# A change to a kernel

A Trainium2 kernel in Tile. Each change is traced through the code before it is run; then its result is given, and at the end why.

## The inputs

From the reference program:

~~~python
D_MODEL = 1024
BATCH = 1
SEQ = 2048
DEPTH = 1
D_INNER = D_MODEL
HEAD_DIM = 64
N_HEADS = D_INNER // HEAD_DIM
N_MIXERS = 2
GRID_W = 64
NA_ROWS = 8
NA_COLS = 16
NA_QBLOCK = 16
NA_KBLOCK = NA_QBLOCK + NA_COLS
DIL_PAIRS = ((128, 1), (512, 4), (2048, 16))
N_DIL_GROUPS = len(DIL_PAIRS)
RMS_EPS = 1e-6
NEG_INF = -1e30
kernel_name = "hybrid_natten_dilated_encoder"
_drawn_inputs = setup_inputs
def setup_inputs(seed: int = 0) -> dict:
    key = jax.random.key(seed)
    ks = jax.random.split(key, 10)
    f32 = jnp.float32
    n_in_a = 4 * D_INNER
    n_in_b = (3 * N_DIL_GROUPS + 1) * D_INNER
    return {
        "x": jax.random.normal(ks[0], (BATCH, SEQ, D_MODEL), f32),
        "norm_0": 1.0 + 0.02 * jax.random.normal(ks[1], (D_MODEL,), f32),
        "w_in_0": jax.random.normal(ks[2], (D_MODEL, n_in_a), f32) * D_MODEL ** -0.5,
        "rpb_0": 0.02 * jax.random.normal(ks[3], (N_HEADS, 2 * NA_ROWS - 1, 2 * NA_COLS - 1), f32),
        "w_out_0": jax.random.normal(ks[4], (D_INNER, D_MODEL), f32) * D_INNER ** -0.5,
        "norm_1": 1.0 + 0.02 * jax.random.normal(ks[5], (D_MODEL,), f32),
        "w_in_1": jax.random.normal(ks[6], (D_MODEL, n_in_b), f32) * D_MODEL ** -0.5,
        "w_out_1": jax.random.normal(ks[7], (D_INNER, D_MODEL), f32) * D_INNER ** -0.5,
        "norm_f": 1.0 + 0.02 * jax.random.normal(ks[8], (D_MODEL,), f32),
    }
def setup_inputs(seed=0):
    import zlib
    import numpy as np
    out = dict(_drawn_inputs(seed))
    spreads = {}
    factors = {'norm_0': 8.0, 'rpb_0': 24.106, 'norm_f': 8.985}
    for name, (base, spread) in spreads.items():
        noise = np.random.default_rng([zlib.crc32(name.encode()), seed]).standard_normal(out[name].shape)
        drawn = base * np.exp(spread * noise) if base else spread * noise
        out[name] = __import__('jax').numpy.asarray(drawn.astype(out[name].dtype))
    for name, factor in factors.items():
        out[name] = (out[name] * factor).astype(out[name].dtype)
    return out
~~~

## The kernel

This version passes the check below. Parts that the changes do not touch are left out, as marked.

~~~python
from contextlib import ExitStack
import numpy as np
import concourse.bass as bass
import concourse.tile as tile
from concourse import mybir
from concourse._compat import with_exitstack
from concourse.masks import make_identity
F32 = mybir.dt.float32
F32R = mybir.dt.float32r
BF16 = mybir.dt.bfloat16
I32 = mybir.dt.int32
AF = mybir.ActivationFunctionType
OP = mybir.AluOpType
PSUM = bass.MemoryType.PSUM
DRAM = bass.MemoryType.DRAM
S, D, H, HD = 2048, 1024, 16, 64
ROWS, GW, KH, KW = 32, 64, 8, 16
NK = D // 128
NU = 4 * D // 256
NP = H // 2
EPS = 1e-6
NEG = -1e30
RES_BUFS, RES_EARLY = 3, 1
KEY_ROWS = [(0, 11), (4, 19), (12, 27), (20, 32)]
HALF_KEYS = [((0, 8), (0, 11)), ((4, 15), (8, 19)), ((12, 23), (16, 27)), ((20, 31), (24, 32))]
TABLES = [(0, 0, 8), (4, 0, 11), (28, 24, 32)]
HALF_TABLE = [(0, 1), (1, 1), (1, 1), (1, 2)]
TAB_N = [(k1 - k0) * 24 for _, k0, k1 in TABLES]
FOURS = [(0, 1, 6, 7), (2, 3, 4, 5)]
EDGE = 8
# ... lines 31 to 48 left out
def build(ctx, tc, x, xr, xt, wg, tab, w_out, n0, nf, out):
    nc = tc.nc
    ctx.enter_context(tc.manual_schedule())
    dram = ctx.enter_context(tc.tile_pool(name="dram", bufs=1, space=DRAM))
# ... lines 53 to 56 left out
    ogd = [dram.tile([128, 4, NP, 128], F32, name=f"ogd{T}") for T in range(4)]
# ... lines 58 to 62 left out
    wp = pool("wp", 8)
    raw = pool("raw", 6)
    kp = pool("kp", 2)
    qp = pool("qp", 2)
    vp = pool("vp", 2)
# ... lines 68 to 73 left out
    sp = pool("sp", 2)
    xp = pool("xp", 8)
    mkp = pool("mkp", 1)
    pt = pool("pt", 1)
    emp = pool("emp", 2)
    ep = pool("ep", 2)
    def sixths():
        t = pt([128, 3072], F32R, "sixths")
        return [t[:, i * 512:i * 512 + 512] for i in range(6)]
    lp = pool("lp", 1)
    ev = pool("ev", 8)
    rbp = pool("rbp", 3)
    tiny = ctx.enter_context(tc.tile_pool(name="tiny", bufs=6))
    banks = ctx.enter_context(tc.tile_pool(name="banks", bufs=8, space=PSUM))
    def bank(n, name):
        return banks.tile([128, n], F32, name=name, tag="bank")
# ... lines 90 to 92 left out
    for _ in range(8):
# ... lines 94 to 109 left out
        for _ in range(3):
# ... lines 111 to 116 left out
    woh, wol = {}, {}
# ... lines 118 to 146 left out
        nc.scalar.activation(tile_, tile_, AF.Square, accum_out=rows[c][:, i:i + 1])
# ... lines 148 to 181 left out
    WV = KINDS["v"] + 2, 1
    items = [("w", (WV[0] + a, 1), b) for b in range(4) for a in range(2)]
# ... lines 184 to 197 left out
        for _ in range(n):
# ... lines 199 to 209 left out
        while it in items[state["used"]:]:
# ... lines 211 to 218 left out
    def store(key, lag, f):
        n = len(later)
        while n and later[n - 1][0] > clock[0] + lag:
            n -= 1
        later.insert(n, (clock[0] + lag, key, f))
    def due(n):
        clock[0] += n
        while later and later[0][0] <= clock[0]:
            later.pop(0)[2]()
    written = set()
    def must(*keys):
        assert all(k in written for k in keys), keys
        for n in range(len(later) - 1, -1, -1):
            if later[n][1] in keys:
                for _ in range(n + 1):
                    later.pop(0)[2]()
                break
# ... lines 236 to 239 left out
    def give(kind, hp, c, t, bank_=False):
        while sum(e[1][0] in "kqg" for e in later) > 1:
# ... lines 242 to 244 left out
        to, at = (lambda o: lay(kind, o), of(kind, t)) if bank_ else (lambda o: o, t)
# ... lines 246 to 257 left out
        nc.scalar.activation(v, p, AF.Copy, scale=rth[:, t:t + 1] if t < 8 else 0.5)
# ... lines 259 to 262 left out
    uses = {1: ("A11", "B11"), 2: ("A12", "B21"), 3: ("S4", "B22"), 4: ("A22", "T4"),
            5: ("S1", "T1"), 6: ("S2", "T2"), 7: ("S3", "T3")}
    quarter = {"A11": 0, "A12": 1, "A21": 2, "A22": 3}
    def seven_products(us, c0, X1, also):
        seq = [(n, P) for n in range(len(us)) for P in order7]
        last = len(us) - 1
        A, F, B, U = {}, {}, {}, {}
# ... lines 270 to 284 left out
        def product(n, P):
# ... lines 286 to 290 left out
            for k in range(4):
                c = slice(k * 128, k * 128 + 128)
                for m in range(3):
                    nc.tensor.matmul(B[n, P], t[:, int(m == 2), c], x[k][int(m == 1)],
                                     start=P in (1, 6, 5) and k == 0 and m == 0, stop=k == 3 and m == 2,
                                     skip_group_check=True)
# ... lines 297 to 301 left out
        def add(n, i, P):
# ... lines 303 to 358 left out
    def load_x(c0, f, k, to, cols=slice(0, 512)):
# ... lines 360 to 363 left out
    def split_to(h, l, t, scale):
        if scale is None:
            nc.scalar.activation(h, t, AF.Copy)
            nc.vector.tensor_tensor(l, t, h.bitcast(F32), OP.subtract)
        else:
            nc.scalar.activation(h, t, AF.Copy, scale=scale)
            nc.vector.scalar_tensor_tensor(l, t, scale, h.bitcast(F32), op0=OP.mult, op1=OP.subtract)
# ... lines 371 to 391 left out
    ps = {}
    def values_of(X1, u, ts, ks):
# ... lines 394 to 396 left out
        for k in ks:
            x = X1["B%d%d" % (k // 4 + 1, ts[0] // 4 % 2 + 1)][k % 4]
            h, l = W[u, k // 2][0][:, k % 2], W[u, k // 2][1][:, k % 2]
            for m, (a, b) in enumerate(((x[0], h), (x[0], l), (x[1], h))):
                for t in ts:
                    o = slice(t % 4 * 128, t % 4 * 128 + 128)
                    nc.tensor.matmul(ps[t], a[:, o], b, start=k == 0 and m == 0, stop=k == NK - 1 and m == 2)
                    due(1)
    def fours(p, n, dt):
        t = p([128, n * 512], dt, "four")
        return [t[:, i * 512:i * 512 + 512] for i in range(n)]
    def places_of(slots):
        for a in slots:
            yield from fours(*a, F32R) if isinstance(a, tuple) else [a]
# ... lines 411 to 413 left out
    def stage_one():
        us = [("k", j) for j in range(4)] + [(k, j) for j in range(4) for k in "qg"]
        X1 = {f: [(xs([128, 512], F32R, "h"), xs([128, 512], F32R, "l")) for _ in range(4)]
              for f in ("B12", "B11", "B21", "B22")}
        spot = mkp([128, 3, 512], F32, "spot")
        land = {f: [p([128, 512], F32, "land") for _ in range(4)] for f, p in (("x22", xp), ("x11", vh))}
        land["x12"] = fours(kp, 2, F32)
        land["x12"] += fours(kp, 2, F32)
        sixth = sixths()
        land["x21"] = [spot[:, k] for k in range(3)] + [lp([128, 512], F32, "land")]
        row_at = fours(emp, 4, F32) + fours(emp, 4, F32)
        slots = places_of([(emp, 4)] * 2 + [(sp, 1)] * 2 + sixth[:2] + [(vh, 1)] * 4 + sixth[2:] + [(kp, 2)] * 2)
        def load(f, k):
            load_x(0, f, k, land[f][k])
        def split(f, t, k, scale=None):
            if f == "T1":
                X1.setdefault(f, []).append((xs([128, 512], F32R, "h"), xs([128, 512], F32R, "l")))
            elif f[0] == "T":
                X1.setdefault(f, []).append((next(slots), next(slots)))
            split_to(*X1[f][k], t, scale and gain(scale, k))
        rows_in = {}
        def load_rows(*hs):
            for t, j in hs:
                rows_in[t, j] = row_at.pop(0)
                nc.sync.dma_start(rows_in[t, j], xr[t * 128:t * 128 + 128, 512 * j:512 * j + 512])
        def square_rows(*hs):
            for t, j in hs:
                row_at.append(rows_in.pop((t, j)))
                square(t, j, row_at[-1])
        def also(n, i):
# ... lines 444 to 447 left out
            if m < 8 and i == 2:
                more_rows[m] = xp([128, 512], F32, "row"), xp([128, 512], F32, "row")
                for j in range(2):
                    nc.sync.dma_start(more_rows[m][j], xr[(8 + m) * 128:(9 + m) * 128, 512 * j:512 * j + 512])
            if m < 8 and i == 6:
                for j, t in enumerate(more_rows.pop(m)):
# ... lines 454 to 460 left out
            if (n, i) == (-3, 5):
                spot2 = mkp([128, 3, 512], F32, "spot")
                L2["x11"] = [spot2[:, k] for k in range(3)] + [lp([128, 512], F32, "land")]
                for k in range(4):
                    load_x(2, "x11", k, L2["x11"][k])
            if (n, i) == (-2, 2):
                L2["x21"] = [xp([128, 512], F32, "land") for _ in range(4)]
# ... lines 468 to 474 left out
            if n == 0:
                if i == 0:
                    for a, b in ((0, 0), (1, 0), (0, 1)):
                        load_v0(0, a, b)
                    X2["B11"] = [(xs([128, 512], F32R, "h"), xs([128, 512], F32R, "l")) for _ in range(4)]
                    for k in (0, 1):
                        split_to(*X2["B11"][k], L2["x11"][k], None)
                elif i == 1:
                    for a, b in ((1, 1), (0, 2), (1, 2)):
                        load_v0(0, a, b)
                    for k in (2, 3):
                        split_to(*X2["B11"][k], L2["x11"][k], None)
                    split_v(0, 0, 0)
                    split_v(0, 1, 0)
                elif i == 2:
                    X2["B21"] = [(xs([128, 512], F32R, "h"), xs([128, 512], F32R, "l")) for _ in range(4)]
                    split_v(0, 0, 1)
                elif i == 3:
                    split_v(0, 1, 1)
                    L2["x12"] = [vh([128, 512], F32, "land") for _ in range(4)]
# ... lines 495 to 498 left out
                elif i in (4, 5):
                    for k in (0, 1) if i == 4 else (2, 3):
                        split_to(*X2["B21"][k], L2["x21"][k], None)
# ... lines 502 to 507 left out
        parts_ = slice(0, 256), slice(256, 512)
        load_v0(0, 0, 0, cols=parts_[0], by=nc.scalar)
        load_x(0, "x11", 0, land["x11"][0], parts_[0])
        nc.scalar.activation(onesr, ones, AF.Copy)
# ... lines 512 to 516 left out
        for b in (1, 2, 3):
            for j in range(2):
                for a in range(2):
                    if b == 1:
                        load_v0(0, a, b, cols=parts_[j])
                    elif j == 0:
                        load_v0(0, a, b, ev([128, 512], F32, "raw") if b == 3 else None)
# ... lines 524 to 530 left out
        for k in range(NK):
            if k == 0:
                for h in range(2):
                    if h == 0:
                        split_v(0, 1, 0, (0,), nc.vector)
                    split_to(*(t[:, parts_[h]] for t in X1["B11"][0]), land["x11"][0][:, parts_[h]], gain("x11", 0))
# ... lines 537 to 540 left out
            elif k == 1:
                split_v(0, 0, 0, (1,))
                split_v(0, 1, 0, (1,))
            elif k % 2 == 0:
# ... lines 545 to 547 left out
            split("B" + f[1:], land[f][k % 4], k % 4, f)
            values_of(X1, 0, (0, 1, 2, 3), (k,))
        for k in range(4):
            split("B12", land["x12"][k], k, "x12")
# ... lines 552 to 556 left out
        for k in range(4):
            split("B22", land["x22"][k], k, "x22")
# ... lines 559 to 562 left out
        for t in range(4):
            evac_v(0, t, ps[t])
        square_rows(*halves_of(1)[:4])
        load_rows(*halves_of(1)[4:])
        for a, b in ((0, 2), (1, 2), (0, 3), (1, 3)):
            load_v0(1, a, b, ev([128, 512], F32, "raw") if b == 3 else None)
        for b in range(4):
            values_of(X1, 0, (6, 7), (2 * b, 2 * b + 1))
            if b == 0:
# ... lines 572 to 575 left out
                for t in (4, 5):
                    evac_v(0, t, ps[t])
# ... lines 578 to 580 left out
        for k in range(4):
            y = ev([128, 512], F32, "y")
            a, b, c = land["x11"][k], land["x12"][k], land["x22"][k]
            nc.scalar.activation(y, b, AF.Copy, scale=gain("x12", k))
            nc.vector.tensor_tensor(b, b, a, OP.subtract)
            nc.vector.scalar_tensor_tensor(c, c, gain("x22", k), y, op0=OP.mult, op1=OP.subtract)
            nc.vector.scalar_tensor_tensor(a, a, gain("x11", k), c, op0=OP.mult, op1=OP.add)
        for t in (6, 7):
            evac_v(0, t, ps[t])
        def tile_v(t, *do):
            values_of(X1, 1, (t,), range(NK))
            for f in do:
                f()
        def t4():
            for k in range(4):
                d = land["x21"][k]
                nc.vector.scalar_tensor_tensor(d, d, gain("x21", k), land["x11"][k], op0=OP.mult, op1=OP.subtract)
# ... lines 598 to 601 left out
        def t1(*ks):
            return lambda: [split("T1", land["x12"][k], k, "x11") for k in ks]
        v = lambda t: lambda: evac_v(1, t, ps[t])
        tile_v(4, some("T2", "x11", 0, 1, 2, 3))
        tile_v(5, v(4), t4, slot(-9), some("T3", "x22", 0, 1))
        tile_v(6, v(5), some("T3", "x22", 2, 3), slot(-8, -7))
        tile_v(7, v(6), lambda: diagonal(0), some("T4", "x21", 0), slot(-6))
        tile_v(0, v(7), lambda: spread_rstd(0), some("T4", "x21", 1), lambda: diagonal(1))
        tile_v(1, v(0), lambda: spread_rstd(1), t1(0, 1, 2))
        tile_v(2, v(1), t1(3), some("T4", "x21", 2, 3))
# ... lines 612 to 623 left out
    def stage_two():
        x12, x11, x21 = L2["x12"], L2["x11"], L2["x21"]
        x22 = [xp([128, 512], F32, "land") for _ in range(4)]
        sixth = sixths()
        for k in range(4):
            load_x(2, "x22", k, x22[k])
        slots = {"T2": places_of([(emp, 4)] + [(kp, 2)] * 2),
                 "T3": places_of([(sp, 1)] * 2 + sixth),
                 "T4": places_of([(vh, 1)] * 4 + [(emp, 4)])}
        def also(n, i):
            if then:
                then.pop(0)()
            if (n, i) == (-1, 5):
                again = mkp([128, 3, 512], F32, "again")
                L2["x12"] = [again[:, k] for k in range(3)] + [lp([128, 512], F32, "again")]
                for k in range(4):
                    load_x(2, "x12", k, L2["x12"][k])
            if n == 0:
# ... lines 642 to 649 left out
                if i == 4:
                    consume(1)
                    X2["B12"] = [(xs([128, 512], F32R, "h"), xs([128, 512], F32R, "l")) for _ in range(4)]
                if i in (4, 5):
                    for k in (0, 1) if i == 4 else (2, 3):
                        split_to(*X2["B12"][k], L2["x12"][k], None)
# ... lines 656 to 658 left out
        def pair(u, ts, *do):
            for b in range(4):
                values_of(X2, u, ts, (2 * b, 2 * b + 1))
# ... lines 662 to 665 left out
        def block(f, x, *ks):
            def g():
                if f not in X2:
                    X2[f] = [(xs([128, 512], F32R, "h"), xs([128, 512], F32R, "l")) for _ in range(4)]
                for k in ks:
                    normed(f, 3, k, x[k])
                    split_to(*X2[f][k], x[k], None)
# ... lines 673 to 677 left out
        def v(u, *ts):
            return lambda: [evac_v(u, t, ps[t]) for t in ts]
        def t123(*ks):
            def g():
                for k in ks:
                    a, b, c = x11[k], x12[k], x22[k]
                    e = nc.gpsimd if k == 3 else nc.vector
                    e.tensor_tensor(c, c, b, OP.subtract)
                    e.tensor_tensor(b, b, a, OP.subtract)
                    e.tensor_tensor(a, a, c, OP.add)
            return g
        def t4(*ks):
            def g():
                for k in ks:
                    nc.gpsimd.tensor_tensor(x21[k], x21[k], x11[k], OP.subtract)
            return g
        def form(f, x, *ks):
            def g():
                for k in ks:
                    h, l = next(slots[f]), next(slots[f])
                    X2.setdefault(f, []).append((h, l))
                    split_to(h, l, x[k], None)
            return g
        def t1(*ks):
            def g():
                for k in ks:
                    split_to(*X2["B12"][k], x12[k], None)
                X2["T1"] = X2["B12"]
            return g
        pair(0, (8, 9), both(w(0, 3), lambda: spread_rstd(3)), block("B12", x12, 0, 1), block("B12", x12, 2, 3),
             block("B22", x22, 0, 1))
        pair(0, (10, 11), both(v(0, 8, 9), block("B22", x22, 2, 3)), both(t123(0), t123(3)), t123(1), t123(2))
        pair(0, (12, 13), v(0, 10, 11), form("T3", x22, 0, 1), both(form("T3", x22, 2, 3), lambda: ahead(-9, -1)),
             form("T2", x11, 0, 1))
        pair(0, (14, 15), both(v(0, 12, 13), form("T2", x11, 2, 3), lambda: ahead(-8, -1)), lambda: ahead(-7, -1),
             both(lambda: ahead(-6, -1), lambda: ahead(-5), t1(0, 1)), both(lambda: ahead(-4), lambda: ahead(-3), lambda: ahead(-2)))
        ahead(-1)
        then = [both(v(0, 14, 15), t1(2, 3)), both(t4(0, 1, 2, 3), form("T4", x21, 0)), form("T4", x21, 1, 2), form("T4", x21, 3)]
        run()
        for k in range(NK):
            for c in (2, 3):
                hh[k, c], hl[k, c] = X2["B%d%d" % (k // 4 + 1, c - 1)][k % 4]
    def values_left():
        for t in range(8, 16):
            c, o = t // 4, slice(t % 4 * 128, t % 4 * 128 + 128)
            p = bank(512, "pv")
# ... lines 724 to 727 left out
            for k in range(NK):
# ... lines 729 to 735 left out
                for m, (x_, w_) in enumerate(((hh[k, c], h), (hh[k, c], l), (hl[k, c], h))):
                    nc.tensor.matmul(p, x_[:, o], w_, start=k == 0 and m == 0, stop=k == NK - 1 and m == 2)
# ... lines 738 to 741 left out
    KT, VT, QT, EM, SG = {}, {}, {}, {}, {}
    LAST, stored_at = {}, {}
    order = [(p, T) for T in range(4) for p in range(NP)]
    pairs = [(p, T, (h, h + 1)) for p, T in order for h in (0, 2)]
    N = len(pairs)
    lastp = {T: p for p, T in order}
    def slot(T, p):
        return 7 if p == lastp[T] else p - (p > lastp[T])
    def load_k(p, T):
        r0, r1 = KEY_ROWS[T]
        must(*[("k", p, c) for c in range(r0 // 8, (r1 + 7) // 8)])
        def keys():
            KT[p, T] = t = kp([128, 1024], F32, "kt")
            n0, n1 = max(r0 * GW - EDGE, 0), min(r1 * GW + EDGE, S)
# ... lines 756 to 762 left out
    def load_q(p, T):
        must(("q", p, T))
        def queries():
            QT[p, T] = t = qp([128, 512], F32, "qt")
            nc.sync.dma_start(t, qd[p][:, T * 512:T * 512 + 512])
        return queries
    def load_v(p, T):
        r0, r1 = KEY_ROWS[T]
        must(*[("v", p // 4, t) for t in range(r0 // 2, (r1 + 1) // 2)])
        rows = vd[p // 4][p % 4].rearrange("(k s) d -> k s d", s=8)[8 * r0:8 * r1]
        VT[p, T] = t = vp([128, 1024], F32, "vt").rearrange("p (s d) -> p s d", s=8)
        nc.sync.dma_start(t[:8 * (r1 - r0)], rows)
    def load_sg(p, T):
        must(("g", p, T))
        SG[p, T] = sp([128, 512], F32, "sgt")
        nc.sync.dma_start(SG[p, T], sgd[p][:, T * 512:T * 512 + 512])
    def load_tab(p, T):
        def table():
            used = sorted(set(HALF_TABLE[T]))
            at = 4 * sum(TAB_N[:used[0]])
            w = 4 * sum(TAB_N[u] for u in used)
            t = emp([128, 1824], F32, "em")[:, :w]
# ... lines 785 to 789 left out
            nc.sync.dma_start(t, tab[p, :, at:at + w])
        return table
    X, PT, O, ST = {}, {}, {}, {}
    XF, kept = {}, {}
    def room(T, C, s):
        a, k = C // 2, 8 * (KEY_ROWS[T][1] - KEY_ROWS[T][0])
        k0, k1 = (8 * (r - KEY_ROWS[T][0]) for r in HALF_KEYS[T][a])
        if (C, s) not in kept:
            kept[C, s] = [xp([128, 512], F32, f"x{s}"), None]
# ... lines 799 to 807 left out
    def scores(i, between=None):
        p, T, cs = pairs[i]
        kt, qt = KT[p, T], QT[p, T]
        got = []
        for C in cs:
# ... lines 813 to 815 left out
            pst = [bank(24 * r, f"s{s}") for s in range(2)]
            for h, b in enumerate(FOURS[C % 2]):
                at = EDGE + (b - 1) * 8 + (k0 - KEY_ROWS[T][0]) * GW
                for s in range(2):
                    e = slice(s * 64, s * 64 + 64)
                    q = b * 64 + a * 32
                    keys = kt[e, at:at + r * GW].rearrange("p (r c) -> p r c", c=GW)[:, :, :24]
                    nc.tensor.matmul(pst[s][h * 32:h * 32 + 32], qt[e, q:q + 32],
                                     keys.rearrange("p r (s c) -> p s r c", c=8), start=True, stop=True)
            got.append((C, pst))
        ST[i] = st = tiny.tile([128, 12], F32, name="st")
        for j, (C, pst) in enumerate(got):
            X[i, C], XF[i, C] = zip(*[room(T, C, s) for s in range(2)])
            for s in range(2):
                o = 2 * j + s
                ps, em = (v.rearrange("p (s k) -> p s k", s=3) for v in (pst[s], EM[p, T, HALF_TABLE[T][C // 2], C % 2, s]))
                nc.vector.tensor_tensor_reduce(X[i, C][s], ps, em, -1.0, 1e38, OP.add, OP.min, st[:, o:o + 1])
            if between and j == 0:
                between()
            for s in range(2):
                o = 2 * j + s
                nc.scalar.activation(X[i, C][s], X[i, C][s], AF.Exp, bias=st[:, o:o + 1], scale=-1.0,
                                     accum_out=st[:, 4 + o:5 + o])
    def normalise(i):
        st = ST.pop(i)
        nc.vector.reciprocal(st[:, 8:12], st[:, 4:8])
        for j, C in enumerate(pairs[i][2]):
            for s in range(2):
                o = 8 + 2 * j + s
                nc.gpsimd.tensor_scalar(X[i, C][s], X[i, C][s], st[:, o:o + 1], 1.0, op0=OP.mult, op1=OP.mult)
    def turns(m):
        p, T = order[m]
        k = 8 * (KEY_ROWS[T][1] - KEY_ROWS[T][0])
        PT[m] = t = pt([128, 3072], F32, "pta")
        to = t.rearrange("p (s j h c q) -> p s j h c q", s=2, j=3, c=4, h=2)
        for j in range(3):
            b = [bank(512, f"ph{h}") for h in range(2)]
            at = [x.rearrange("p (s c q) -> p s c q", s=2, c=4) for x in b]
            cs = [[c for c in range(4) if 0 <= 4 * h + c - 1 + j < 8] for h in range(2)]
            for s in range(2):
                for C in range(4):
                    for h in range(2):
                        q = slice(64 * h, 64 * h + 64)
                        g = 2 * (C % 2 != h)
                        to_ = at[h][:k, s, g:g + 2, C // 2 * 32:C // 2 * 32 + 32]
                        nc.tensor.transpose(to_, XF[2 * m + C // 2, C][s][q, j * k:j * k + k], ident[q, q])
            for h in range(2):
                c = slice(cs[h][0], cs[h][-1] + 1)
                (nc.vector.tensor_copy if h else lambda o, i_: nc.scalar.activation(o, i_, AF.Copy))(
                    to[:k, :, 2 - j, h, c], at[h][:k, :, c])
    def values(m):
        p, T = order[m]
        k = 8 * (KEY_ROWS[T][1] - KEY_ROWS[T][0])
        o = bank(512, "o")
        vt = VT.pop((p, T))
        t = PT.pop(m).rearrange("p (s b q) -> p s b q", s=2, q=64)
        for C in range(4):
            X.pop((2 * m + C // 2, C))
            XF.pop((2 * m + C // 2, C))
        for strip in range(8):
            g0, g1 = max(strip - 1, 0), min(strip + 1, 7)
            b = 9 * g0 + 8 * (1 - strip)
            for s in range(2):
                nc.tensor.matmul(o[s * 64:s * 64 + 64, g0 * 64:g1 * 64 + 64].rearrange("d (g q) -> d g q", q=64),
                                 vt[:k, strip, s * 64:s * 64 + 64], t[:k, s, b:b + 9 * (g1 - g0) + 1:9],
                                 start=strip == 0, stop=strip == 7, skip_group_check=True)
        og = ev([128, 512], F32, "og")
        nc.vector.tensor_tensor(og, o, SG.pop((p, T)), OP.mult)
        def keep():
            nc.sync.dma_start(ogd[T][:, :, slot(T, p)], og.rearrange("p (i q) -> p i q", i=4))
            written.add(("og", p, T))
            stored_at[p, T] = clock[0]
        def direct():
            t = lp([128, 512], F32R, "last")
# ... lines 890 to 896 stand in the diff
    def late_loads():
        for j in range(2):
            nc.sync.dma_start(accs[j], bass.AP(tensor=nf.tensor, offset=nf.offset + 512 * j,
                                               ap=[[0, 128], [1, 512]]))
# ... lines 901 to 907 stand in the diff
    def og_ready(n):
        T = n // 4
        return all(("og", p, T) in written and clock[0] - stored_at[p, T] >= (12 if T else 5) for p in range(NP)
                   if slot(T, p) < parts(n))
    def whole(n):
        return parts(n) == NK or n // 4 in LAST
    def load_og(n):
        T, i = divmod(n, 4)
        must(*[("og", p, T) for p in range(NP) if slot(T, p) < parts(n)])
        if n == 1:
            G[n] = [ep([128, 4, 128], F32, "ograw") for _ in range(2)]
            for j, t in enumerate(G[n]):
                w = min(4 * j + 4, parts(n)) - 4 * j
                nc.sync.dma_start(t[:, :w], ogd[T][:, i, 4 * j:4 * j + w])
            return
        t = (wp if n else mkp)([128, NK, 128], F32, "ograw")
        G[n] = [t[:, :4], t[:, 4:]]
        nc.sync.dma_start(t[:, :parts(n)], ogd[T][:, i, :parts(n)])
    def load_res(n, j):
        RES[n, j] = rbp([128, 512], F32, "xr")
        nc.sync.dma_start(RES[n, j], x[n * 128:n * 128 + 128, 512 * j:512 * j + 512])
    def split_og(n):
        t = G[n]
        state["event"] = clock[0]
        h, l = wp([128, NK, 128], F32R, "gh"), wp([128, NK, 128], F32R, "gl")
        for j in range(2):
            s = slice(4 * j, min(4 * j + 4, parts(n)))
            r = t[j][:, :s.stop - s.start]
            nc.scalar.activation(h[:, s], r, AF.Copy)
            nc.vector.tensor_tensor(l[:, s], r, h[:, s].bitcast(F32), OP.subtract)
        G[n] = [(h[:, i], l[:, i]) for i in range(parts(n))]
        if parts(n) < NK:
            q = slice(n % 4 * 128, n % 4 * 128 + 128)
            G[n].append((LAST[n // 4][0][:, q], LAST[n // 4][1][:, q]))
    squared = [0]
    def add_rows(n, j, ps):
        xr = RES.pop((n, j))
        state["event"] = clock[0]
        if j == 0:
# ... lines 947 to 968 stand in the diff
            squared[0] += 1
        store(("y", n, j), 5, square)
    def finish(n):
# ... lines 972 to 994 stand in the diff
            store(("y", n), 44, send)
        else:
            roots.append((clock[0] + 8, n, root, scale, send))
    roots = []
    ended = [False]
    def run_roots():
        while roots and (roots[0][0] <= clock[0] or ended[0]):
            _, n, root, scale, send = roots.pop(0)
            root()
            store(("y", n), 6, scale)
            store(("y", n), 24, send)
    turns_ = [(0, 0), (1, 0), (2, 0), (0, 1), (1, 1), (2, 1)] + [(n, j) for n in range(3, tiles) for j in range(2)]
    place = {}
    for k, (n, j) in enumerate(turns_):
        place.setdefault(n, k)
    ready = dict(loaded=0, split=0, res=RES_EARLY)
    late["loaded_at"] = {}
    def more_og():
        n = ready["loaded"]
        load_og(n)
        late["loaded_at"][n] = now()
# ... lines 1016 to 1021 left out
    def split_rows():
        n = ready["split"]
        if n < ready["loaded"] and "turn" in ready and place[n] <= ready["turn"] + (1 if split_run[0] == runs[0] else 3) and now() - late["loaded_at"][n] >= 40 and whole(n) \
                and sum(1 if len(g) == 2 else 2 for g in G.values()) <= 6:
# ... lines 1026 to 1029 left out
    def outputs():
        loaded_at = late["loaded_at"]
# ... lines 1032 to 1034 left out
        def ahead(k, i=0):
            n = ready["loaded"]
            if n < tiles and place[n] <= k + 4 and og_ready(n):
                more_og()
            if ready["res"] < min(squared[0] + RES_BUFS, k + 3, len(turns_)):
# ... lines 1040 to 1045 left out
        for k, (n, j) in enumerate(turns_):
            while n >= ready["loaded"]:
# ... lines 1048 to 1050 left out
            while n >= ready["split"]:
                while not whole(ready["split"]):
                    yield None
                split_og(ready["split"])
                ready["split"] += 1
            p = bank(512, "po")
            who = {slot(n // 4, q): q for q in range(NP)}
            for i in range(NK):
                gh, gl = G[n][i]
                q = who[i]
                while (q, j) not in woh:
                    consume(1, True)
                if k < 6 and i % 2 == 0:
                    consume(1)
                nc.tensor.matmul(p, gh, woh[q, j], start=(i == 0), stop=False)
                yield 1
                nc.tensor.matmul(p, gl, woh[q, j], start=False, stop=False)
                yield 1
                nc.tensor.matmul(p, gh, wol[q, j], start=False, stop=(i == NK - 1))
                yield 1
                ahead(k, i)
            while k >= ready["res"]:
                more_rows()
            add_rows(n, j, p)
# ... lines 1075 to 1080 stand in the diff
    first = 14
# ... lines 1082 to 1091 stand in the diff
        while credit[0] > 0 or credit[0] > -calm_debt and clock[0] - state["event"] < calm:
            if alive[0]:
                got = next(fill, None)
                if got is None:
                    alive[0] = False
                    continue
            else:
                got = next(outs, None)
                if got is None:
                    due(max(credit[0], 0.0))
# ... lines 1102 to 1107 stand in the diff
            store(("load",), lag + k * step, f)
    def all_loads():
        while any(e[1][0] == "load" for e in later):
            later.pop(0)[2]()
    def begin(m):
        all_loads()
        if m >= 1:
            later_loads([lambda: load_sg(*order[m - 1])], 1, 0)
        if m < cycles:
            later_loads([lambda: load_v(*order[m])], 4, 0)
        if m + 1 < cycles:
            p, T = order[m + 1]
            later_loads([load_tab(p, T)], 12, 0)
            later_loads([load_k(p, T)], 14, 0)
    def middle(m):
        if m + 1 < cycles:
            later_loads([load_q(*order[m + 1])], 1, 0)
    stage_one()
    stage_two()
    attending[0] = True
    nc.scalar.preload_act_table_set("natural_log_exp_and_others")
    for m in range(cycles + 1):
        a = amount[m] - 6
        begin(m)
        feed(6)
        if m:
            normalise(2 * m - 1)
        run_roots()
        middle(m)
        if m:
            for k in range(4):
                if not split_rows() and k % 2:
                    consume(1, turn=True)
                feed(a * (0.17, 0.17, 0.17, 0.19)[k])
        else:
            feed(a * 0.7)
# ... lines 1144 to 1150 stand in the diff
            scores(2 * m)
            if m == 0:
                for _ in range(2):
                    consume(1, turn=True)
                    feed(first / 2)
            scores(2 * m + 1, lambda: normalise(2 * m))
        if m:
            values(m - 1)
# ... lines 1159 to 1167 stand in the diff
    x = np.asarray(inputs["x"]).reshape(S, D)
    xp = x.reshape(4, 8, 8, 8, D).transpose(0, 2, 1, 3, 4).reshape(S, D)
    xc = x.reshape(ROWS, 8, 8, D).transpose(0, 2, 1, 3).reshape(S, D)
    w = np.asarray(inputs["w_in_0"]).reshape(NK, 128, NU, 256).transpose(2, 1, 0, 3)
    wg = np.array([w[u] if KINDS["v"] <= u < KINDS["g"] else w[u].reshape(128, NK, 2, 128).transpose(0, 2, 1, 3).reshape(128, NK, 256)
                   for u in range(NU)]).reshape(NU, 128, 2 * D)
    arrays = {
        "x": np.ascontiguousarray(xp),
        "xr": np.ascontiguousarray(xc),
        "xt": np.ascontiguousarray(xc.T),
        "wg": np.ascontiguousarray(wg),
        "tab": np.ascontiguousarray(bias_tables(np.asarray(inputs["rpb_0"]))),
        "w_out": np.ascontiguousarray(np.asarray(inputs["w_out_0"])),
        "n0": np.ascontiguousarray(np.asarray(inputs["norm_0"]).reshape(NK, 128).T),
        "nf": np.ascontiguousarray(np.asarray(inputs["norm_f"])),
    }
    nc = _bacc.Bacc("TRN2", target_bir_lowering=False, num_devices=1, dynamic_dma_scratch_size=2048)
    args = [nc.dram_tensor(f"in_{n}_dram", a.shape, mybir.dt.from_np(a.dtype), kind="ExternalInput").ap()
            for n, a in arrays.items()]
    args.append(nc.dram_tensor("out_0_dram", (S, D), F32, kind="ExternalOutput").ap())
    with tile.TileContext(nc) as tc:
        build(tc, *args)
    r = _run(nc, [{f"in_{n}_dram": a for n, a in arrays.items()}], core_ids=[0])
    y = r.results[0]["out_0_dram"].reshape(4, 8, 8, 8, D).transpose(0, 2, 1, 3, 4)
    return np.ascontiguousarray(y).reshape(1, S, D)
~~~

## The check

Each version is built for the chip and then run in the instruction-level simulator with its race detector on. The run must end, and the outputs must be finite and agree with the reference within bounds. A version can fail by a data race, a semaphore race, a deadlock, NaN or inf, wrong values, a read of memory that it has not written, or a refusal by the build. The simulator fills memory that was never written with NaN and refuses most reads of bytes that still belong to an earlier tile. Tile gives a tile its slot at its first write; tiles of one tag take their slots in the order in which the code first writes them, while other ready work may be reordered; a deadlock over slots is found when the kernel is built.

## Change 1, to the kernel above

~~~diff
--- before.py
+++ after.py
@@ -890,7 +890,7 @@
             LAST[T] = h, l = t[:, :256], t[:, 256:]
             nc.scalar.activation(h, og[:, :256], AF.Copy)
             nc.vector.tensor_tensor(l, og[:, :256], h.bitcast(F32), OP.subtract)
-        if p == lastp[T]:
+        if T < 2 and p == lastp[T]:
             store(("last", T), 2, direct)
         store(("og", p, T), 4, keep)
     late = {}
@@ -901,7 +901,7 @@
             store(("nf", j), 40, lambda j=j: nc.scalar.activation(accs[j], accs[j], AF.Copy, scale=(0.5 * D) ** 0.5))
         late["nf"] = accs
     RES, G, Y = {}, {}, {}
-    tiles = S // 128
+    tiles = S // 256
     def parts(n):
         T, i = divmod(n, 4)
         return NK - 1 if i < 2 else NK
@@ -947,22 +947,6 @@
             Y[n] = [], tiny.tile([128, 8], F32, name="st3")
         y, st = (raw if j else ev)([128, 512], F32, "y"), Y[n][1]
         Y[n][0].append(y)
-        if n == tiles - 1:
-            cut = [slice(0, 256), slice(256, 512)] if j else [slice(0, 512)]
-            for s in cut:
-                nc.vector.tensor_tensor(y[:, s], ps[:, s], xr[:, s], OP.add)
-            for k, s in enumerate(cut):
-                to = st[:, (j if k == 0 else 5):(j if k == 0 else 5) + 1]
-                nc.scalar.activation(xr[:, s], y[:, s], AF.Square, scale=0.5 ** 0.5, accum_out=to)
-            if j == 0:
-                nc.vector.tensor_scalar(st[:, 6:7], st[:, 0:1], 0.5 * D * EPS, None, op0=OP.add)
-            else:
-                nc.vector.tensor_scalar(st[:, 7:8], st[:, 1:2], st[:, 6:7], None, op0=OP.add)
-            w = (raw if j else ev)([128, 512], F32, "yw")
-            nc.vector.tensor_tensor(w, y, late["nf"][j], OP.mult)
-            Y[n][0][j] = w
-            squared[0] += 1
-            return
         nc.vector.tensor_tensor(y, ps, xr, OP.add)
         def square():
             nc.scalar.activation(xr, y, AF.Square, scale=0.5 ** 0.5, accum_out=st[:, j:j + 1])
@@ -972,23 +956,15 @@
         y, st = Y[n]
         h, r, a = st[:, 2:3], st[:, 3:4], st[:, 4:5]
         def root():
-            if n == tiles - 1:
-                nc.scalar.activation(h, st[:, 5:6], AF.Ln, bias=st[:, 7:8], scale=1.0)
-            else:
-                nc.vector.tensor_scalar(a, st[:, 0:1], st[:, 1:2], 0.5 * D * EPS, op0=OP.add, op1=OP.add)
-                nc.scalar.activation(h, a, AF.Ln)
+            nc.vector.tensor_scalar(a, st[:, 0:1], st[:, 1:2], 0.5 * D * EPS, op0=OP.add, op1=OP.add)
+            nc.scalar.activation(h, a, AF.Ln)
             nc.scalar.activation(r, h, AF.Exp, scale=-0.5)
         def scale():
-            if n == tiles - 1:
-                nc.scalar.activation(y[0], y[0], AF.Copy, scale=r)
-                nc.vector.tensor_scalar(y[1], y[1], r, None, op0=OP.mult)
-            else:
-                for j in range(2):
-                    nc.vector.scalar_tensor_tensor(y[j], y[j], r, late["nf"][j], op0=OP.mult, op1=OP.mult)
+            for j in range(2):
+                nc.vector.scalar_tensor_tensor(y[j], y[j], r, late["nf"][j], op0=OP.mult, op1=OP.mult)
         def send():
             for j in range(2):
-                (nc.scalar if n == tiles - 1 and j == 0 else nc.sync).dma_start(
-                    out[n * 128:n * 128 + 128, 512 * j:512 * j + 512], y[j])
+                nc.sync.dma_start(out[n * 128:n * 128 + 128, 512 * j:512 * j + 512], y[j])
         if ended[0]:
             store(("y", n), 12, root)
             store(("y", n), 24, scale)
@@ -1075,6 +1051,223 @@
             if j == 1:
                 del G[n]
                 finish(n)
+    free4, free2, grow, junk = [], [], [], []
+    def get4():
+        return free4.pop(0) if free4 else wp([128, 1024], F32, "t4")
+    def get2():
+        if not free2:
+            return grow.pop(0)([128, 512], F32, "t2")
+        return free2.pop(0)
+    WO, RW = {}, {}
+    A, F, B, U, R, STF = {}, {}, {}, {}, {}, {}
+    order_t = [(0, 1), (1, 1), (0, 2), (1, 2), (2, 1),
+               (0, 6), (2, 2), (0, 7), (0, 5), (0, 4), (0, 3),
+               (1, 6), (3, 1), (1, 7), (1, 5), (1, 4), (1, 3),
+               (2, 6), (3, 2), (2, 7), (2, 5), (2, 4), (3, 6), (2, 3),
+               (3, 7), (3, 5), (3, 4), (3, 3)]
+    def load_raw_w(k, ts):
+        RW[k] = dict(zip(("B11", "B12", "B21", "B22"), ts))
+        for f, t in RW[k].items():
+            r, c = int(f[1]) - 1, int(f[2]) - 1
+            nc.sync.dma_start(t, w_out[(4 * r + k) * 128:(4 * r + k + 1) * 128, c * 512:c * 512 + 512])
+    def sum_w(k, f, e):
+        b = RW[k]
+        to, x_, y_, o = {"T3": ("B22", "B22", "B12", OP.subtract), "T1": ("B12", "B12", "B11", OP.subtract),
+                         "T2": ("B11", "B11", "B22", OP.add), "T4": ("B21", "B21", "B11", OP.subtract)}[f]
+        e.tensor_tensor(b[to], b[x_], b[y_], o)
+    def split_w(k, f, h, l):
+        WO[f, k] = h, l
+        split_to(h, l, RW[k][{"T3": "B22", "T1": "B12", "T2": "B11", "T4": "B21"}[f]], None)
+    def load_a(n, t=None):
+        T, i = 2 + n // 2, 2 * n % 4
+        must(*[("og", p, T) for p in range(NP)])
+        t = (t or get4()).rearrange("p (s c) -> p s c", c=128)
+        nc.sync.dma_start(t, ogd[T][:, i])
+        A[n, "a"] = t.rearrange("p s c -> p (s c)")
+        A[n, "A11"], A[n, "A12"] = (t[:, 4 * j:4 * j + 4].rearrange("p s c -> p (s c)") for j in range(2))
+    def load_b(n, ts):
+        T, i = 2 + n // 2, 2 * n % 4 + 1
+        must(*[("og", p, T) for p in range(NP)])
+        for j, t in enumerate(ts):
+            A[n, "A2%d" % (j + 1)] = t
+            nc.sync.dma_start(t.rearrange("p (s c) -> p s c", c=128), ogd[T][:, i, 4 * j:4 * j + 4])
+    def row(n, a):
+        return (8 + 2 * n + a) * 128
+    def load_r(n, a, c):
+        R[n, a, c] = t = get2()
+        nc.sync.dma_start(t, x[row(n, a):row(n, a) + 128, 512 * c:512 * c + 512])
+    def sum_a(n, f):
+        a, b, o = {"S1": ("A21", "A22", OP.add), "S2": ("S1", "A11", OP.subtract),
+                   "S3": ("A11", "A21", OP.subtract), "S4": ("A12", "S2", OP.subtract)}[f]
+        A[n, f] = get2() if f in ("S1", "S2") else A[n, {"S3": "A21", "S4": "A12"}[f]]
+        nc.gpsimd.tensor_tensor(A[n, f], A[n, a], A[n, b], o)
+    def form_a(n, P):
+        F[n, P] = t = get4().bitcast(F32R).rearrange("p (m c) -> p m c", m=2)
+        split_to(t[:, 0], t[:, 1], A[n, uses[P][0]], None)
+    def product_o(n, P):
+        if P in (1, 6, 5):
+            B[n, P] = bank(512, "pt")
+            for Q in {1: (2,), 6: (7, 4), 5: (3,)}[P]:
+                B[n, Q] = B[n, P]
+        t = F.pop((n, P))
+        for k in range(4):
+            c = slice(k * 128, k * 128 + 128)
+            for m in range(3):
+                nc.tensor.matmul(B[n, P], t[:, int(m == 2), c], WO[uses[P][1], k][int(m == 1)],
+                                 start=P in (1, 6, 5) and k == 0 and m == 0, stop=k == 3 and m == 2,
+                                 skip_group_check=True)
+                due(1)
+        free4.append(t.rearrange("p m c -> p (m c)").bitcast(F32))
+    def square_o(n, a, c):
+        if not junk:
+            junk.append(get2())
+        if (n, a) not in STF:
+            STF[n, a] = tiny.tile([128, 8], F32, name="st3")
+        nc.scalar.activation(junk[0], R[n, a, c], AF.Square, scale=0.5 ** 0.5, accum_out=STF[n, a][:, c:c + 1])
+    def finish_o(n, a):
+        st = STF[n, a]
+        def root():
+            nc.vector.tensor_scalar(st[:, 4:5], st[:, 0:1], st[:, 1:2], 0.5 * D * EPS, op0=OP.add, op1=OP.add)
+            nc.scalar.activation(st[:, 2:3], st[:, 4:5], AF.Ln)
+            nc.scalar.activation(st[:, 3:4], st[:, 2:3], AF.Exp, scale=-0.5)
+        def scale():
+            for c in range(2):
+                y = R[n, a, c]
+                nc.vector.scalar_tensor_tensor(y, y, st[:, 3:4], late["nf"][c], op0=OP.mult, op1=OP.mult)
+        def send():
+            for c in range(2):
+                nc.sync.dma_start(out[row(n, a):row(n, a) + 128, 512 * c:512 * c + 512], R[n, a, c])
+                free2.append(R[n, a, c])
+        store(("y", n, a), 6, root)
+        store(("y", n, a), 12, scale)
+        store(("y", n, a), 24, send)
+    def last_row():
+        n, a = 3, 0
+        st, y, p = STF[n, a], R[n, a, 1], B[n, 3]
+        for k, o in enumerate((slice(0, 256), slice(256, 512))):
+            nc.vector.tensor_tensor(y[:, o], p[:, o], y[:, o], OP.add)
+        for k, o in enumerate((slice(0, 256), slice(256, 512))):
+            nc.scalar.activation(junk[0][:, o], y[:, o], AF.Square, scale=0.5 ** 0.5, accum_out=st[:, 1 + 4 * k:2 + 4 * k])
+        nc.vector.tensor_scalar(st[:, 7:8], st[:, 1:2], st[:, 6:7], None, op0=OP.add)
+        w = get2()
+        nc.vector.tensor_tensor(w, y, late["nf"][1], OP.mult)
+        nc.scalar.activation(st[:, 2:3], st[:, 5:6], AF.Ln, bias=st[:, 7:8], scale=1.0)
+        nc.scalar.activation(st[:, 3:4], st[:, 2:3], AF.Exp, scale=-0.5)
+        nc.scalar.activation(R[n, a, 0], R[n, a, 0], AF.Copy, scale=st[:, 3:4])
+        nc.vector.tensor_scalar(w, w, st[:, 3:4], None, op0=OP.mult)
+        for c in range(2):
+            (nc.scalar if c == 0 else nc.sync).dma_start(out[row(n, a):row(n, a) + 128, 512 * c:512 * c + 512], w if c else R[n, a, 0])
+    def evac_o(n, P):
+        p = B[n, P]
+        if P == 1:
+            U[n, 1] = get2()
+            nc.scalar.activation(U[n, 1], p, AF.Copy)
+        elif P == 2:
+            nc.vector.tensor_tensor(R[n, 0, 0], p, R[n, 0, 0], OP.add)
+            nc.gpsimd.tensor_tensor(R[n, 1, 0], R[n, 1, 0], U[n, 1], OP.add)
+            square_o(n, 0, 0)
+            if n == 3:
+                st = STF[n, 0]
+                nc.vector.tensor_scalar(st[:, 6:7], st[:, 0:1], 0.5 * D * EPS, None, op0=OP.add)
+                store(("w",), 8, lambda: nc.vector.tensor_tensor(R[n, 0, 0], R[n, 0, 0], late["nf"][0], OP.mult))
+        elif P == 6:
+            U[n, 2] = get2()
+            nc.vector.tensor_tensor(U[n, 2], p, U[n, 1], OP.add)
+            nc.gpsimd.tensor_tensor(R[n, 0, 1], R[n, 0, 1], U[n, 2], OP.add)
+        elif P == 7:
+            U[n, 3] = U[n, 2]
+            nc.vector.tensor_tensor(U[n, 3], p, U[n, 1], OP.add)
+            nc.gpsimd.tensor_tensor(R[n, 1, 1], R[n, 1, 1], U[n, 3], OP.add)
+            free2.append(U[n, 1])
+        elif P == 5:
+            nc.vector.tensor_tensor(R[n, 1, 1], p, R[n, 1, 1], OP.add)
+            square_o(n, 1, 1)
+            free2.append(U[n, 3])
+        elif P == 4:
+            nc.vector.tensor_tensor(R[n, 1, 0], p, R[n, 1, 0], OP.add)
+            square_o(n, 1, 0)
+            finish_o(n, 1)
+        elif (n, P) == (3, 3):
+            last_row()
+        else:
+            nc.vector.tensor_tensor(R[n, 0, 1], p, R[n, 0, 1], OP.add)
+            square_o(n, 0, 1)
+            finish_o(n, 0)
+    places = {}
+    def before_end(m):
+        if m == cycles - 4:
+            t = mkp([128, 3, 512], F32, "raww")
+            load_raw_w(0, [t[:, 0], t[:, 1], t[:, 2], lp([128, 512], F32, "raww")])
+        if m == cycles - 2:
+            sum_w(0, "T3", nc.gpsimd)
+            sum_w(0, "T1", nc.gpsimd)
+        if m == cycles - 1:
+            sum_w(0, "T2", nc.gpsimd)
+            sum_w(0, "T4", nc.gpsimd)
+            load_b(0, [ep([128, 512], F32, "og2") for _ in range(2)])
+            load_a(0, wp([128, 1024], F32, "og4"))
+        if m == cycles:
+            places[0] = fours(emp, 4, F32R) + fours(kp, 2, F32R)
+    def after_turns():
+        ts = [xp([128, 512], F32, "raww") for _ in range(8)]
+        load_raw_w(1, ts[:4])
+        load_raw_w(2, ts[4:])
+    def tail():
+        for k in range(4):
+            for f, q, j in (("B11", k, 0), ("B21", 4 + k, 0), ("B22", 4 + k, 1)):
+                WO[f, k] = woh[q, j], wol[q, j]
+        load_a(1, wp([128, 1024], F32, "og4"))
+        places[1] = fours(emp, 4, F32R) + fours(kp, 2, F32R)
+        places[2] = [qp([128, 512], F32R, "tw") for _ in range(2)] + fours(vp, 2, F32R) + fours(vp, 2, F32R)
+        places[3] = sixths()
+        grow.extend([sp] * 2 + [raw] * 4 + [ev] * 4 + [rbp] * 3 + [ev] * 2 + [raw] * 2)
+        dve, pool_ = nc.vector, nc.gpsimd
+        base = 576 - fed[0]
+        slots_ = {u: base + 12 * i for i, u in enumerate(order_t)}
+        def at(t, f, *a):
+            store(("tail",), t, lambda: f(*a))
+        def split3(k, f):
+            split_w(k, f, places[k].pop(0), places[k].pop(0))
+        def t1(k):
+            split_w(k, "T1", woh[k, 1], wol[k, 1])
+        def raw3():
+            load_raw_w(3, [get2() for _ in range(4)])
+        def done_w(k):
+            free2.extend(RW[k].values())
+        def form_and_free(n, P):
+            form_a(n, P)
+            for v in {3: ("a",), 6: ("S2",), 5: ("S1",), 7: ("A21",), 4: ("A22",)}.get(P, ()):
+                (free4 if v == "a" else free2).append(A[n, v])
+        for n in range(4):
+            at_ = {P: slots_[n, P] for P in range(1, 8)}
+            for a, c, P in ((0, 0, 2), (1, 0, 2), (0, 1, 6), (1, 1, 7)):
+                at(max(at_[P] - 40, 0), load_r, n, a, c)
+            if n > 1:
+                at(14 if n == 2 else base + 72, load_a, n)
+            if n:
+                at(at_[6] - 90, lambda n=n: load_b(n, [get2() for _ in range(2)]))
+            at(at_[6] - 60, sum_a, n, "S1")
+            at(at_[6] - 52, sum_a, n, "S2")
+            at(max(at_[6] - 44, at_[2] - 20), sum_a, n, "S4")
+            at(at_[6] - 30, sum_a, n, "S3")
+            for P in range(1, 8):
+                at(max(at_[P] - 23, 1), form_and_free, n, P)
+        for t, f, *a in ((1, split3, 0, "T2"), (5, split3, 0, "T3"), (9, split3, 0, "T4"), (12, raw3),
+                         (16, sum_w, 1, "T3", dve), (16, sum_w, 2, "T3", pool_), (19, sum_w, 1, "T1", dve),
+                         (19, sum_w, 2, "T1", pool_), (22, sum_w, 1, "T2", dve), (22, sum_w, 2, "T2", pool_),
+                         (26, split3, 1, "T2"), (30, split3, 1, "T3"), (base + 2, t1, 0), (base + 3, done_w, 0),
+                         (40, split3, 2, "T2"), (44, split3, 2, "T3"), (48, sum_w, 3, "T3", dve), (52, sum_w, 3, "T1", dve),
+                         (56, sum_w, 3, "T2", dve), (60, split3, 3, "T2"), (64, split3, 3, "T3"), (68, t1, 1), (72, t1, 2),
+                         (76, t1, 3), (70, sum_w, 2, "T4", pool_), (78, sum_w, 3, "T4", pool_), (80, sum_w, 1, "T4", dve),
+                         (84, split3, 1, "T4"), (88, done_w, 1), (92, split3, 2, "T4"), (96, split3, 3, "T4"),
+                         (100, done_w, 2), (100, done_w, 3)):
+            at(t, f, *a)
+        while next(outs, 0) != 0:
+            due(1)
+        for n, P in order_t:
+            product_o(n, P)
+            evac_o(n, P)
+        due(1e9)
     cycles = len(order)
     early, end_of_it = 16, 24
     amount = [early] * 10
@@ -1082,10 +1275,11 @@
     amount[0] -= first / 2
     amount[1] += first
     calm_debt = 4
-    amount += [(192 + 546 - sum(amount) - first - end_of_it) / (cycles - 10)] * (cycles - 10) + [end_of_it]
+    amount += [(192 + 384 - 33 - sum(amount) - first - end_of_it) / (cycles - 10)] * (cycles - 10) + [end_of_it]
     fill = values_left()
     outs = outputs()
     credit = [0.0]
+    fed = [0]
     alive = [True]
     def feed(n, calm=0):
         credit[0] += n
@@ -1102,6 +1296,7 @@
                     credit[0] = min(credit[0], 0.0)
                     return
             credit[0] -= got
+            fed[0] += got
             due(got)
     def later_loads(fs, lag, step):
         for k, f in enumerate(fs):
@@ -1144,7 +1339,9 @@
         feed(a * 0.3, 8)
         if m:
             turns(m - 1)
+        before_end(m)
         if m == cycles:
+            after_turns()
             all_loads()
             feed(6)
         else:
@@ -1159,9 +1356,7 @@
         runs[0] += 1
     ended[0] = True
     store(("roots",), 8, run_roots)
-    while next(outs, 0) != 0:
-        due(1)
-    due(1e9)
+    tail()
 def kernel(**inputs):
     import concourse.bacc as _bacc
     from concourse.bass_utils import run_bass_kernel_spmd as _run
~~~

### Trace

1. Hunks in order.
 - `values`: `direct` (an `lp` tile) runs only for T < 2.
 - `tiles` falls from 16 to 8, so `outputs()` covers T 0 and 1.
 - `add_rows` and `finish` lose their `n == tiles - 1` branches.
 - New helpers compute rows 8..15 by seven products per pair of row tiles. They use wp, sp, raw, ev, rbp, emp, kp, qp, vp, pt, mkp, lp, ep, xp, `tiny` and `banks`.
 - `amount` is resized and `fed` counts the units fed.
 - `before_end` and `after_turns` are called in the loop, and `tail()` replaces the final drain.

2. Removed special branches. For n = 7 `finish` takes the ordinary path: st[0] and st[1] are written by `square`, and st[4] is summed from them. Columns 5 to 7 are no longer read there. Nothing dangles.

3. LAST and `whole`. Tiles 0, 1, 4 and 5 have `parts` = 7 and append LAST[0] or LAST[1], which are still written. For T = 2 and 3 no reader of LAST remains. `keep` still stores all four column groups of p = 7, and `lastp[T]` is 7, so `slot(T, p)` equals p. Thus ogd[T][:, i] holds the heads in weight-row order.

4. Algebra. In place, T3 = B22-B12, T1 = B12-B11, T2 = B11+T3, T4 = B21-T2. The order T3, T1, T2, T4 reads each raw block before it is overwritten. S1 = A21+A22, S2 = S1-A11, S3 = A11-A21, S4 = A12-S2.
 - Bank {1,2} gives P1+P2 = C11.
 - Bank {6,7,4} ends at P6+P7+P4. R[n,1,0] also gets U1, which completes C21.
 - U2 = P6+P1 goes to R[n,0,1], and bank {5,3} adds P5+P3 = C12.
 - U3 = (P6+P7)+U1, plus P5 read before P3, gives C22.
 All four agree, since T4 has the sign that makes P4 additive.

5. PSUM flags. `start=P in (1, 6, 5) and k == 0 and m == 0` opens each shared bank; P2, P7, P4 and P3 accumulate. The Trainium skill on PSUM states that a matmul without `first_mm` adds where the bit is set and that a synchronised read of a partial sum is allowed. The ScalarE or VectorE read between P1 and P2 is in the same tile, so Tile orders it against the next write. GpSimd operands R, U and A are all in SBUF. Each VectorE add has one PSUM input.

6. Does the new `lp` tile at m = 28 block? The sum of `amount` is 167 when the tail amounts are computed, so the rest is (192+384-33-167-14-24)/22 = 15.36. After the feeds of cycle 28 the total is about 181 + 19·15.36 = 473, or 281 output units beyond the 192 of `fill`. Turn 11 is (5,1), units 264 to 287; its i = 7 matmuls, at about 285, read LAST[1]. So `load_raw_w(0, ...)` can precede, in code, the last reads of the old `lp` tile.
 The DMA on sync then waits for those matmuls. Before them PE has scores(56), scores(57) and values(27). Their K, Q and tables were issued by begin(28)'s `all_loads` or earlier, V(27) in cycle 27, and SG(27) at lag 1. The matmuls come in cycle 29's first two feeds, and their G and woh are already resident. Nothing PE needs stands behind the waiting DMA, so the wait ends. That is a stall and not a cycle.

7. Other early loads. mkp's earlier tiles are finished by m = 28. At m = 31 `load_a(0)` and `load_b(0)` need T = 2's keys in `written`; values(23) ran at m = 24. `after_turns` takes 8 xp tiles after turns(31), the last reader of the scores.

8. Tail clock. The sum is 543, so base would be 576-543 = 33, the figure used below; cycle 32's second `feed(6)` makes it about 6 less, and it adapts through `fed` otherwise. Outputs use `base` dues, then each product uses 12, matching `base + 12 * i`. keep(7,3) has lag 4, and `load_a(2)` runs at 14, so the `must` assertion holds.

9. In-place hazards in emission order.
 - n = 0: P2 at 57 and P6 at 93. S1 at 33, S2 at 41, S4 at 49 (after P2's form at 34), S3 at 63, P6's form at 70, which frees S2. S4 has read S2 by then.
 - n = 1: P2 at 69, P6 at 165; S4 at 121, P6's form at 142.
 - n = 3: P2 at 249 and P6 at 297. S4 at 253 follows P2's form at 226, and P6's form is at 274.
 "a" is freed at P3's form, last of its readers.

10. Weights. T2 splits end at 60, before P6 at 93; T3 at 64, before P7 at 117; T1 at 76, before P5 at 129; T4 at 96, before P4 at 141. t1(0) overwrites woh[0,1] at base+2, after the outputs end. The places lists hold six entries for each k, in the T2, T3, T4 pop order.

11. Can `get2` run dry? `grow` has 2+4+4+3+2+2 = 17. By time 33 nine are taken (four raw, four R, one S1). At 36 `done_w(0)` returns four. By 77 about 14 fresh ones are out, and at 88 and 100 twelve more return. No empty pop follows.
 Raw slots: at time 17 four are taken, with y(6,1) and then y(7,1) making six, the size of the pool. y(5,1) is sent in cycle 30 or soon after. The last two raw entries of `grow` come after those sends.

12. wp: A for n = 0, 1 and 2, G[7]'s two halves and two or three F tiles make at most eight. F(0,1) returns at 45, before the form at 46. `tiny` "st3": the seventh tile, STF[2,1] at index 20, follows the finish of (0,0) at index 10. Banks: about six are live at most, under eight.

13. `last_row`: st[6] comes from st[0] at P2, st[7] = st[1]+st[6], and st[5] enters the Ln. R[3,0,0] was multiplied by nf at lag 8 after its square, so the Copy with scale completes it. The rows `(8 + 2 * n + a)` match between x and out.

14. Checks of the F32R producer rule: `form_a` writes through a `bitcast(F32R)` view, so the matmul's operand is written as F32R. The pool helper, the split lines of `consume` and `values_left`'s yields are left out and not judged.

15. Weighing: no fault follows from the printed lines. The riskiest access is the `lp` tile of `load_raw_w(0, ...)` over LAST[1]; it is closed by cycle 29's first two feeds, which emit the last readers behind nothing that waits on the blocked queue. The forecast is that the version passes, with residual risk in slots and the hidden helpers.

Verdict before the run: it passes the check (chance of passing: 74 in 100).

### Result

The version deadlocked.

~~~text
DeadlockException: Deadlock detected!
Tile last_8207 (needed by I-8208, InstActivation from kernel.py::891) is waiting for a slot of tag 'lp' of pool 'lp' (bufs=1); all of that tag's slots are held by last_6704.
If the tiles on a line above must be live at the same time, raise bufs= for their tag or give some of them another tag.
  line 1383, in kernel: with tile.TileContext(nc) as tc:
~~~

## Trying a fix

`last_8207` needs the only slot of `lp`, held by `last_6704`. Line 891 is the Copy in `direct`, so these are LAST[1] and LAST[0]. LAST[0] is last read at turn 4, (1,1), i = 7, near output unit 120, or 312 with the 192 of `fill`. `direct` for T = 1 follows values(15), in cycle 16. The new `amount` line gives 15.36 units a cycle: about 181 + 7·15.36 = 288 after cycle 16 and 304 after cycle 17. The old 24.2 gave about 350. ScalarE therefore waits at the Copy, later Exps stand behind it, and PE's transposes wait for those ahead of the LAST[0] matmuls: a cycle. Step 6 examined only the later `raww` tile. The repair can avoid a second live LAST. At this pace tiles 4 and 5 can read all heads from `ogd`, without more space.

~~~diff
--- before.py
+++ after.py
@@ -891,5 +891,5 @@
             nc.scalar.activation(h, og[:, :256], AF.Copy)
             nc.vector.tensor_tensor(l, og[:, :256], h.bitcast(F32), OP.subtract)
-        if T < 2 and p == lastp[T]:
+        if T == 0 and p == lastp[T]:
             store(("last", T), 2, direct)
         store(("og", p, T), 4, keep)
@@ -904,6 +904,5 @@
     tiles = S // 256
     def parts(n):
-        T, i = divmod(n, 4)
-        return NK - 1 if i < 2 else NK
+        return NK - 1 if n < 2 else NK
     def og_ready(n):
         T = n // 4
~~~

LAST[0] becomes the only `last` tile. Its readers end near unit 312, about cycle 18, long before `raww` takes `lp` at m = 28, so both waits close. Tiles 4 and 5 now need the store of (7,1), emitted early in cycle 17. `og_ready` lets tile 4 load near 304, and turn 8 starts at 384. Their splits then cover eight parts like tiles 6 and 7. The remaining risk lies in tail slots, left-out helpers and a later fault that this deadlock hid. Chance of passing: 66 in 100.

The patched version was refused by the build.

~~~text
DOES NOT COMPILE: [INTERNAL_ERROR] [NCC_INLA001] Unhandled exception with message: === BIR verification failed ===
Reason: Instruction output is consumed by FP32r matmult I-11462 but is not rounded to FP32r
Instruction: I-11242
Opcode: TensorTensor
Instruction Source: (TensorTensor: I-11242)Source Kernel "kernel:"File "kernel.py",line 1102
Output index: 0
Argument AP:
Access Pattern: [[1024,128],[1,512]]
Offset: 512
Memory Location: {og4_10892}@SB<0,77568>(128x4096)#Internal DebugInfo: <og4_10892||[128, 1024]>
[cut]
~~~

### A second try, on top of the first

The first fault is gone: the build got past the slots, and a second fault now shows. Line 1102 of the patched file is the GpSimd `tensor_tensor` in `sum_a`. Offset 512 with 512 columns of `og4_10892` is A12, the second half of an A tile, where S4 is written in place as plain F32. After P3's form, `form_and_free` puts that tile in `free4`. A later `form_a` takes it by `get4().bitcast(F32R)`, and its product reads it, so one memory location has an unrounded writer and an FP32r matmul reader. The later split overwrites it, yet the verifier still objects. The message is cut after its first frames. A and F tiles need separate tile objects. Drawing each afresh from `wp` supplies that, as `ograw` and `gh` already do. `free2` tiles reach no matmul directly.

~~~diff
--- before.py
+++ after.py
@@ -1051,7 +1051,7 @@
                 del G[n]
                 finish(n)
-    free4, free2, grow, junk = [], [], [], []
-    def get4():
-        return free4.pop(0) if free4 else wp([128, 1024], F32, "t4")
+    free2, grow, junk = [], [], []
+    def get4(dt=F32):
+        return wp([128, 1024], dt, "t4")
     def get2():
         if not free2:
@@ -1102,5 +1102,5 @@
         nc.gpsimd.tensor_tensor(A[n, f], A[n, a], A[n, b], o)
     def form_a(n, P):
-        F[n, P] = t = get4().bitcast(F32R).rearrange("p (m c) -> p m c", m=2)
+        F[n, P] = t = get4(F32R).rearrange("p (m c) -> p m c", m=2)
         split_to(t[:, 0], t[:, 1], A[n, uses[P][0]], None)
     def product_o(n, P):
@@ -1117,5 +1117,4 @@
                                  skip_group_check=True)
                 due(1)
-        free4.append(t.rearrange("p m c -> p (m c)").bitcast(F32))
     def square_o(n, a, c):
         if not junk:
@@ -1236,6 +1235,6 @@
         def form_and_free(n, P):
             form_a(n, P)
-            for v in {3: ("a",), 6: ("S2",), 5: ("S1",), 7: ("A21",), 4: ("A22",)}.get(P, ()):
-                (free4 if v == "a" else free2).append(A[n, v])
+            for v in {6: ("S2",), 5: ("S1",), 7: ("A21",), 4: ("A22",)}.get(P, ()):
+                free2.append(A[n, v])
         for n in range(4):
             at_ = {P: slots_[n, P] for P in range(1, 8)}
~~~

No tile now carries both plain F32 sums and FP32r operands. Liveness in code order stays as before: from `base + 72` to `base + 97` four A tiles and about three F tiles need seven of the eight `wp` slots. Earlier, A for n = 0 to 2, the two halves of G[7] and two F tiles also make seven. Each older tile's last use precedes the write that takes its slot. Numeric bounds, races and the hidden helpers remain the risk. Chance of passing: 72 in 100.

The patched version passed the check.

The pass confirms both mends as a pair; the second was never run without the first, and the version was not run on a chip. They cure the faults for the check: the first breaks the wait, while the second removes no wrong value, since the split already overwrote S4 before the matmul, and only gives the verifier tiles without an unrounded writer. Given up are LAST[1]'s on-chip path, so tiles 4 and 5 wait for pair 7's store, and reuse through `free4`. "PE's transposes wait for those" is false: `turns(16)` reads cycle 16's Exps. `values(16)` waits, for ScalarE's copies into PT[16].

## Why change 1 failed

The deciding rule comes from the message and the check: a tile of a one-slot tag cannot be written until its holder is released. In cycle 17, TensorE's `values(16)` reads `PT[16]`, part of which `turns(16)` copies on ScalarE, behind LAST[1]'s Activation. The LAST[0] matmuls that this Activation waits for come after `values(16)` in TensorE's order: a cycle. Before the change about 158 output units were issued through cycle 16, past the 120 needed; that protected the tag. The readers are derived from the printed code; that `fill` costs 192 units is taken from the `amount` formula, since the yields of `values_left` are left out.

The second rule comes from the verifier's refusal: where an FP32r matmul reads a tile's location, a plain F32 compute result written there is refused, even if a rounded split overwrites it before the matmul. Before the change the A tiles and their sums in `wp` did not exist. Separate tiles may still share a slot, as the passing run shows.

On a chip. The build stops while the instructions are being ordered, so no program exists and nothing reaches a chip.

The trace in hindsight. Step 3 stopped short, with a sentence that is true in itself: "Tiles 0, 1, 4 and 5 have `parts` = 7 and append LAST[0] or LAST[1], which are still written". It checked that a writer exists, not that LAST[0]'s readers precede LAST[1]'s write in the one `lp` slot. Step 6 had the right rate, 15.36, and asked the right question, but only of `raww` over LAST[1] at cycle 28. The same sum at cycle 16 gives about 96 output units against the 120 that turn (1,1) needs; `amount`, `turns_` and `lp = pool("lp", 1)` are all printed.

Step 15's "no fault follows from the printed lines" is therefore false, and it named the wrong `lp` pair as the riskiest. In the patched version that pair is gone too, since LAST[1] does not exist.

Step 14 looked at `form_a`'s own writes, not at S4's plain F32 write into a tile that `free4` later hands to `form_a`. The patched version allocates F tiles as F32R outright; whether the bitcast on a tile never used for A would build was not run.

To carry over. When a change lowers the rate at which work is issued, recount for every tag in the unchanged code, one-slot tags first, whether the last reader of the tile that holds the slot is still issued before the write that needs the slot. Where it is not, check that nothing this reader must wait for stands behind that write. When a tile object is recycled into an FP32r matmul, check every compute write to it, not only the last one.
